# A change to a kernel

A Trainium2 kernel in raw Bass. Each change is traced through the code before it is run; then its result is given, and at the end why.

## The inputs

From the reference program:

~~~python
D_MODEL = 1024
BATCH = 1
SEQ = 1024
DEPTH = 1
HEAD_DIM = 64
N_HEADS = D_MODEL // HEAD_DIM
N_HEADS_SB = N_HEADS // 2
N_HEADS_DIL = N_HEADS - N_HEADS_SB
D_SB = N_HEADS_SB * HEAD_DIM
D_DIL = N_HEADS_DIL * HEAD_DIM
D_IN = 3 * D_SB + 3 * D_DIL
D_FF = 2816
DILATED_PATTERNS = ((128, 1), (512, 4), (2048, 16))
BLOCK = 128
ROPE_THETA = 10000.0
RMS_EPS = 1e-6
HALF_STEP = 0.5
kernel_name = 'hybrid_stickbreak_dilated_macaron'
_drawn_inputs = setup_inputs
def setup_inputs(seed: int = 0) -> dict:
    key = jax.random.key(seed)
    ks = jax.random.split(key, 16)
    def normal(k, shape, scale):
        return jax.random.normal(k, shape, jnp.float32) * scale
    def gain(k, shape):
        return 1.0 + 0.02 * jax.random.normal(k, shape, jnp.float32)
    dm, df = D_MODEL ** -0.5, D_FF ** -0.5
    return {
        'x': normal(ks[0], (BATCH, SEQ, D_MODEL), 1.0),
        'ffn1_norm': gain(ks[1], (DEPTH, D_MODEL)),
        'ffn1_w_gate': normal(ks[2], (DEPTH, D_MODEL, D_FF), dm),
        'ffn1_w_up': normal(ks[3], (DEPTH, D_MODEL, D_FF), dm),
        'ffn1_w_down': normal(ks[4], (DEPTH, D_FF, D_MODEL), df),
        'mix_norm': gain(ks[5], (DEPTH, D_MODEL)),
        'w_in': normal(ks[6], (DEPTH, D_MODEL, D_IN), dm),
        'sb_out_norm': gain(ks[7], (DEPTH, D_SB)),
        'dil_out_norm': gain(ks[8], (DEPTH, D_DIL)),
        'w_out': normal(ks[9], (DEPTH, D_MODEL, D_MODEL), dm),
        'ffn2_norm': gain(ks[10], (DEPTH, D_MODEL)),
        'ffn2_w_gate': normal(ks[11], (DEPTH, D_MODEL, D_FF), dm),
        'ffn2_w_up': normal(ks[12], (DEPTH, D_MODEL, D_FF), dm),
        'ffn2_w_down': normal(ks[13], (DEPTH, D_FF, D_MODEL), df),
        'final_norm': gain(ks[14], (D_MODEL,)),
    }
def setup_inputs(seed=0):
    import zlib
    import numpy as np
    out = dict(_drawn_inputs(seed))
    spreads = {}
    factors = {'ffn1_norm': 5.052,
     'sb_out_norm': 5.703,
     'dil_out_norm': 5.956,
     'ffn2_norm': 8.0,
     'final_norm': 2.873}
    for name, (base, spread) in spreads.items():
        noise = np.random.default_rng([zlib.crc32(name.encode()), seed]).standard_normal(out[name].shape)
        drawn = base * np.exp(spread * noise) if base else spread * noise
        out[name] = jnp.asarray(drawn.astype(out[name].dtype))
    for name, factor in factors.items():
        out[name] = (out[name] * factor).astype(out[name].dtype)
    return out
~~~

## The kernel

This version passes the check below. Parts that the changes do not touch are left out, as marked.

~~~python
from contextlib import ExitStack
import numpy as np
import concourse.bass as bass
from concourse import mybir
F32 = mybir.dt.float32
F32R = mybir.dt.float32r
ALU = mybir.AluOpType
ACT = mybir.ActivationFunctionType
P = 128
SEQ = 1024
D = 1024
DFF = 2816
HEAD = 64
HALF = 512
TT = SEQ // P
KT = D // P
CH = 2
PAIRS = 4
GROUP = D // 2
# ... lines 20 to 22 left out
class Norm:
    def __init__(self, sem, tag, b, gain, xn_hi, xn_lo):
        self.b, self.gain, self.xn_hi, self.xn_lo = b, gain, xn_hi, xn_lo
        self.square_root = sem(f"{tag}_sum_of_squares_and_root")
        self.rstd = sem(f"{tag}_rstd")
# ... lines 28 to 53 left out
    def turn(self, pe, r, bank, read=0):
        b, half, f = self.b, r // 2, 4 * (r % 2)
# ... lines 56 to 65 left out
        half, f = r // 2, 4 * (r % 2)
# ... lines 67 to 70 left out
    def lo_part(self, dve, r, bank):
        half, f = r // 2, 4 * (r % 2)
        for j in range(4):
            cols = slice(half * HALF, (half + 1) * HALF)
# ... lines 75 to 86 left out
RING = 8
# ... lines 88 to 93 left out
DOWN = ((H11, "w00", 0, True, (0, 0)), (H21, "w10", 4, True, (0, 0)), (HS2, T2_AT, 0, False, (0, 1)),
# ... lines 95 to 99 left out
def ffn_block(nc, b, sem, tag, weights, norm, next_norm, t, scratch, x_src, store, load_x=False, next_weights=None,
              final_gain=None):
    with ExitStack() as ctx:
# ... lines 103 to 150 left out
        y_added = sem(f"{tag}_y_added")
# ... lines 152 to 418 left out
        def _(dve):
# ... lines 420 to 424 left out
            def add(c, p, at, bank):
# ... lines 426 to 461 left out
            def add_down(i):
                half, cols = DOWN[i][4]
                for j in range(4):
# ... lines 465 to 467 left out
                    at = rows[:, r, cols * HALF:(cols + 1) * HALF]
# ... lines 469 to 554 left out
        def _(pe):
# ... lines 556 to 568 left out
            def gate_up(n):
# ... lines 570 to 585 left out
                hi, lo = ring(True, n % RING), ring(False, n % RING)
                for k in range(KT // 2):
                    pe.matmul(out, hi[:, k, :], x_hi[kind][:, k, :], start=(OPENS[kind] and k == 0), stop=False,
                              skip_group_check=True)
                    pe.matmul(out, hi[:, k, :], x_lo[kind][:, k, :], start=False, stop=False, skip_group_check=True)
                    last = pe.matmul(out, lo[:, k, :], x_hi[kind][:, k, :], start=False, stop=(k == KT // 2 - 1),
                                     skip_group_check=True)
                last.then_inc(product, 1)
            def down(m):
                i, c = m // NP, m % NP
                _, _, bank, opens, _ = DOWN[i]
                hi, lo = b_op(True, m), b_op(False, m)
                pe.wait_ge(op_split, m + 1)
                for j in range(4):
# ... lines 600 to 602 left out
                    pe.matmul(out, hi[:, 0, tok], hi[:, 1, :], start=(opens and c == 0), stop=False,
                              skip_group_check=True)
                    pe.matmul(out, hi[:, 0, tok], lo[:, 1, :], start=False, stop=False, skip_group_check=True)
                    last = pe.matmul(out, lo[:, 0, tok], hi[:, 1, :], start=False, stop=(c == NP - 1),
                                     skip_group_check=True)
# ... lines 608 to 629 left out
STEPS = 8
SB_KIND, DIL_KIND = 0, 1
HALVES = 6
# ... lines 633 to 646 left out
BANKS = bank_count(STEPS)
# ... lines 648 to 668 left out
    if s == STEPS - 1 and project:
        return it + (kind + 1) // 2, (kind + 1) % 2, 0
    return None
# ... lines 672 to 685 stand in the diff
    with ExitStack() as ctx:
        def sb(name, shape, dt=F32):
            return ctx.enter_context(nc.sbuf_tensor(f"heads_{name}", shape, dt))
        with ExitStack() as early:
            def until_last_run(name, shape, dt=F32):
                return early.enter_context(nc.sbuf_tensor(f"heads_{name}", shape, dt))
# ... lines 692 to 697 left out
            v_turned = until_last_run("v_feature_major", [P, HALF])
            sb_hi = [until_last_run(f"{n}_hi0", [P, SEQ], F32R) for n in "qk"]
            sb_lo = [until_last_run(f"{n}_lo0", [P, SEQ], F32R) for n in "qk"]
# ... lines 701 to 710 stand in the diff
        log_count_sb = sb("log_count", [P, SEQ])
        wt = sb("wt", [P, 4, 4, 2, P], F32R)
        o_stage = sb("o_stage", [HEAD, 2, SEQ])
        w_raw, w_hi, w_lo = [b.w_raw[:, i, :, :] for i in range(2)], b.w_hi, b.w_lo
        qk_hi = [sb_hi, [sb(f"{n}_hi1", [P, SEQ], F32R) for n in "qk"]]
        qk_lo = [sb_lo, [sb(f"{n}_lo1", [P, SEQ], F32R) for n in "qk"]]
        v_both = [sb_v, sb("v_both1", [P, TT, 2, P], F32R)]
        o_low = sb("o_low", [HEAD, 2, P])
        weight = [[b.scaled[:, 2 * s + a, :] for a in range(2)] for s in range(2)]
        row_max, neg_max, row_sum, row_inv = (sb(n, [P, 4]) for n in ("row_max", "neg_max", "row_sum", "row_inv"))
# ... lines 721 to 724 left out
        proj_ready, proj_free = sem("proj_ready"), sem("proj_free")
# ... lines 726 to 734 left out
        turned, turn_hi_done, turn_split = sem("turned"), sem("turn_hi_done"), sem("turn_split")
        out_w_loaded = [sem(f"out_w_loaded{i}") for i in range(KT // 2)]
        out_w_hi_done, out_w_gained, out_w_split = (sem(f"out_w_{n}") for n in ("hi_done", "gained", "split"))
# ... lines 738 to 748 stand in the diff
        z_banks = [b.ps[:, 2 * a:2 * a + 2, :].rearrange("p a c -> p (a c)") for a in range(2)]
        values = b.ps[:, BANK_PV, :].rearrange("p (a n c) -> p a n c", a=2, n=2)
        def n_keys(s):
# ... lines 752 to 759 left out
            k = kind + ahead
            return it + k // 2, k % 2
# ... lines 762 to 776 stand in the diff
                n = 3 * kind + piece
                slot = n % 2
                first = address(sp, (6 * it + n) * P)
                sp.wait_ge(w_split, 2 + 6 * it + n - 1)
# ... lines 781 to 808 stand in the diff
                for head in range(2):
                    for part in range(2):
                        src = head * HEAD + part * 32
                        dst = head * HEAD + (1 - part) * 32
                        sp.dma_start(rot_swap[j % 2][dst:dst + 32, :], qk_raw[j % 2][src:src + 32, :]
                                     ).then_inc(rot_swapped[j % 2], 16)
            def store_part(it, kind, part):
                cols = slice(part * HALF, (part + 1) * HALF)
                sp.wait_ge(o_copied, 1 + STEPS * run(it, kind) + 4 * part + 4)
                for head in range(2):
                    first = address(sp, kind * GROUP + it * P + head * HEAD)
                    sp.dma_start(o_dram[bass.ds(first, HEAD), cols], o_stage[:, head, cols]
                                 ).then_inc(o_stored[part], 16)
            def one_run(it, kind, project=True, more=True):
# ... lines 823 to 826 left out
                if kind1 == DIL_KIND:
# ... lines 828 to 831 left out
                if kind1 == DIL_KIND:
# ... lines 833 to 835 left out
                if more:
                    load_weights(it2, kind2, K)
# ... lines 838 to 874 stand in the diff
            sp.sem_inc(w_loaded[0], 16)
            sp.sem_inc(w_loaded[1], 16)
            load_weights(0, 0, V)
            sp.wait_ge(b.x_stored, 16 * TT)
# ... lines 879 to 883 left out
            sp.sem_inc(o_stored[0], 32)
            sp.sem_inc(o_stored[1], 32)
# ... lines 886 to 892 left out
        def _(pool):
# ... lines 894 to 900 left out
            def split_weights(it, kind, piece):
                n = 3 * kind + piece
                slot = n % 2
                pool.wait_ge(w_hi_done, 6 * it + n + 1)
                pool.tensor_tensor(w_lo[slot][:, :, :], w_raw[slot][:, :, :], w_hi[slot][:, :, :].bitcast(F32),
                                   ALU.subtract).then_inc(w_split, 1)
            def rotate_cos(it, j):
                half = PRODUCTS[j][1]
                n = ROTATED * it + j
                pool.wait_ge(proj_free, 1 + HALVES * run(it, DIL_KIND) + j + 1)
# ... lines 911 to 913 left out
            def projected_lo(it, j):
                piece, half = PRODUCTS[j]
                cols = slice(half * HALF, (half + 1) * HALF)
                pool.wait_ge(sb_hi_done, ROTATED * it + j + 1)
                pool.tensor_tensor(qk_lo[SB_KIND][piece][:, cols], qk_raw[j % 2][:, :],
                                   qk_hi[SB_KIND][piece][:, cols].bitcast(F32), ALU.subtract).then_inc(sb_split, 1)
            def step(it, kind, s):
# ... lines 921 to 933 left out
                if ENDS.get(s) == 2:
                    split_weights(it1, kind1, V)
                if more_after(it, True) and ENDS.get(s) == 3:
                    split_weights(*pair_of(it, kind, 2), Q)
            def split_out_weights(f):
                raw = out_w_raw(f)
# ... lines 940 to 972 stand in the diff
                if j == 2:
                    split_weights(0, 0, V)
# ... lines 975 to 978 left out
            with pool.Fori(0, PAIRS - 1) as it:
                one_run(it, SB_KIND)
                one_run(it, DIL_KIND)
            one_run(PAIRS - 1, SB_KIND)
            last_run()
        @block.scalar
        def _(act):
            def split_weights(it, kind, piece):
                n = 3 * kind + piece
                slot = n % 2
                act.wait_ge(w_loaded[slot], 16 * (3 * it + n // 2 + 1))
                done = {Q: -2, K: 0, V: 3}[piece]
                if not (piece != V and isinstance(it, int) and run(it, kind) == 0):
                    act.wait_ge(proj_ready, 1 + HALVES * run(it, kind) + done)
                act.activation(w_hi[slot][:, :, :], w_raw[slot][:, :, :], ACT.Copy).then_inc(w_hi_done, 1)
            def gates(it, s, a):
                nk = n_keys(s)
                keys = slice(SEQ - nk, SEQ)
                act.wait_ge(z_ready, 1 + 2 * STEPS * run(it, SB_KIND) + 2 * s + a + 1)
# ... lines 998 to 1014 left out
            def weights_hi(it, kind, s, j, v_turn):
                n = 1 + TURNS * run(it, kind) + turn_index(s, j, v_turn)
                bank = BANK_TURN + turn_index(s, j, v_turn) % 2
                act.wait_ge(pv_ready, BANKS * run(it, kind) + bank_count(s) + j + 1)
# ... lines 1019 to 1028 left out
            def projected(it, kind, j, bank=BANK_PROJ):
                piece, half = PRODUCTS[j]
                cols = slice(half * HALF, (half + 1) * HALF)
                act.wait_ge(proj_ready, 1 + HALVES * run(it, kind) + j + 1)
                if piece == V:
                    act.activation(v_turned[:, :], b.ps[:, bank, :], ACT.Copy).then_inc(proj_free, 1)
                else:
# ... lines 1036 to 1039 left out
                    act.activation(qk_raw[j % 2][:, :], b.ps[:, bank, :], ACT.Copy).then_inc(proj_free, 1)
                if piece != V and kind == SB_KIND:
                    act.wait_ge(proj_free, 1 + HALVES * run(it, kind) + j + 1)
                    act.activation(qk_hi[kind][piece][:, cols], qk_raw[j % 2][:, :], ACT.Copy).then_inc(sb_hi_done, 1)
            def split_out_weights(f):
                if f == 0:
                    act.wait_ge(proj_ready, 1 + HALVES * 2 * PAIRS)
# ... lines 1047 to 1061 stand in the diff
                act.activation(root[:, cols], b.ps[:, sums_bank(i), 0:cols.stop - cols.start], ACT.Sqrt,
                               scale=1.0 / GROUP, bias=b.eps[:, 0:1]).then_inc(root_done, 1)
            def rotated_hi(it, j):
                piece, half = PRODUCTS[j]
                act.wait_ge(rot_sum, ROTATED * it + j + 1)
                act.activation(qk_hi[DIL_KIND][piece][:, half * HALF:(half + 1) * HALF], rot_out[:, :],
                               ACT.Copy).then_inc(rot_hi_done, 1)
            def values_low(it, kind, s):
                act.wait_ge(pv_ready, 4 + BANKS * run(it, kind) + bank_count(s + 1))
                act.activation(o_low[:, :, :], values[HEAD:P, :, 0, :], ACT.Copy
                               ).then_inc(o_low_done, 1)
            def step(it, kind, s, project=True, last=False):
# ... lines 1074 to 1079 left out
                if v_turned_in(it, kind, s, project):
                    i = turn_index(s, -1, True)
                    v_hi_part(*v_turned_in(it, kind, s, project), 1 + TURNS * run(it, kind) + i, BANK_TURN + i % 2)
                for j in range(banks_of(s)):
# ... lines 1084 to 1086 left out
                    if values_done(it, kind, s, j):
                        values_low(*values_done(it, kind, s, j))
                    if ahead and not leads and j == 0:
# ... lines 1090 to 1099 stand in the diff
                    projected(it1, kind1, ENDS[s])
                if project and s == 0:
                    split_weights(it1, kind1, K)
                if project and ENDS.get(s) == 2:
# ... lines 1104 to 1116 stand in the diff
                for s in range(first, end):
                    step(it, kind, s, project, last)
            norm.hi_part(act, 2, 0)
            for j in range(HALVES):
                projected(0, 0, j, first_bank(j))
                if j == 0:
                    norm.hi_part(act, 3, 0)
# ... lines 1124 to 1139 left out
        def _(dve):
# ... lines 1141 to 1145 left out
            def masked_max(it, s, a):
# ... lines 1147 to 1149 left out
                dve.wait_ge(z_ready, 1 + 2 * STEPS * run(it, DIL_KIND) + 2 * s + a + 1)
                dve.wait_ge(turned, stage_free(it, DIL_KIND, s))
# ... lines 1152 to 1182 left out
            def v_lo_part(it, kind, half, n, bank):
                dve.wait_ge(turn_hi_done, n + 1)
                part = slice(4 * half, 4 * half + 4)
# ... lines 1186 to 1189 left out
            def values_out(it, kind, s):
                if s % 4 == 0:
                    dve.wait_ge(o_stored[s // 4], 32 * (run(it, kind) + 1))
# ... lines 1193 to 1199 left out
            def rotate(it, j):
                half = PRODUCTS[j][1]
                cols = slice(half * HALF, (half + 1) * HALF)
                n = ROTATED * it + j
                dve.wait_ge(rot_swapped[j % 2], 64 * (ROTATED // 2 * it + j // 2 + 1))
                dve.tensor_tensor(rot_swap[j % 2][:, :], rot_swap[j % 2][:, :], sin_sb[:, cols], ALU.mult).then_inc(rot_sin, 1)
                dve.wait_ge(rot_sin, n + 1)
                dve.wait_ge(rot_cos, n + 1)
                dve.tensor_tensor(rot_out[:, :], rot_out[:, :], rot_swap[j % 2][:, :], ALU.add).then_inc(rot_sum, 1)
            def rotated_lo(it, j):
                piece, half = PRODUCTS[j]
                cols = slice(half * HALF, (half + 1) * HALF)
# ... lines 1212 to 1215 left out
            def step(it, kind, s, project=True, last=False):
# ... lines 1217 to 1220 left out
                if project and kind1 == DIL_KIND and ENDS.get(s - 1, HALVES) < ROTATED:
                    rot = (it1, ENDS[s - 1])
                leads = nkind == DIL_KIND
                if ahead and leads:
                    elementwise(nit, nkind, ns, 0)
                if v_turned_in(it, kind, s, project):
# ... lines 1227 to 1232 stand in the diff
                    if ahead and not leads and j == 0:
                        elementwise(nit, nkind, ns, 0)
                    if ahead and j == (0 if leads else min(1, banks_of(s) - 1)):
                        elementwise(nit, nkind, ns, 1)
# ... lines 1237 to 1259 stand in the diff
                                         in1=norm.xn_hi[:, f, :].bitcast(F32), op0=ALU.mult, op1=ALU.subtract
                                         ).then_inc(out_w_split, 1)
            def reciprocals(i):
                cols = sums_columns(i)
# ... lines 1264 to 1283 stand in the diff
                for s in range(first, end):
                    step(it, kind, s, project, last)
            norm.lo_part(dve, 2, 0)
            for j in range(HALVES):
                if j == 0:
# ... lines 1289 to 1295 stand in the diff
                for a in range(2):
                    ones = dve.memset(stay[s][a][:, SEQ:SEQ + 1], 1.0)
            ones.then_inc(tables_ready, 1)
# ... lines 1299 to 1301 left out
            with dve.Fori(0, PAIRS - 1) as it:
                one_run(it, SB_KIND, 2)
                one_run(it, DIL_KIND)
# ... lines 1305 to 1308 left out
        def _(pe):
            def project(it, kind, u0, u1, bank=BANK_PROJ, ahead=0):
                for u in range(u0, u1):
# ... lines 1312 to 1314 left out
                    hi, lo = w_hi[n % 2], w_lo[n % 2]
                    cols = slice(half * HALF, (half + 1) * HALF)
                    out = b.ps[:, bank, :]
                    if k == 0:
                        pe.wait_ge(w_split, 2 + 6 * it + n + 1)
                        if not (ahead and j == 0):
                            pe.wait_ge(proj_free, 1 + HALVES * run(it, kind) + j - ahead)
# ... lines 1322 to 1324 left out
                    if k == KT - 1:
                        last.then_inc(proj_ready, 1)
# ... lines 1327 to 1361 left out
            def turn_weights(it, kind, s, j, v_turn):
# ... lines 1363 to 1365 left out
                pe.wait_ge(turn_split, 1 + TURNS * run(it, kind) + n - 1)
# ... lines 1367 to 1371 left out
            def turn_v(it, kind, half, bank, before):
                pe.wait_ge(proj_free, 1 + HALVES * run(it, kind) + ROTATED + half + 1)
# ... lines 1374 to 1379 left out
            def weighted_values(it, kind, s, j, v_turn):
                pe.wait_ge(turn_split, 1 + TURNS * run(it, kind) + turn_index(s, j, v_turn) + 1)
                if j == 0:
                    pe.wait_ge(o_copied, 1 + STEPS * run(it, kind) + s)
# ... lines 1384 to 1386 left out
                last.then_inc(pv_ready, 1)
            def values_behind(it, kind, s, j, n):
                bank = banks_back(it, kind, s, j, n)
                if bank:
                    it0, kind0, s0, _ = bank
                    weighted_values(*bank, not (isinstance(it0, int) and it0 == PAIRS - 1 and kind0 == DIL_KIND))
            def step(it, kind, s, proj=True, last=False):
# ... lines 1394 to 1397 left out
                if v_turned_in(it, kind, s, proj):
                    i = turn_index(s, -1, True)
                    turn_v(*v_turned_in(it, kind, s, proj), BANK_TURN + i % 2, 1 + TURNS * run(it, kind) + i - 1)
# ... lines 1401 to 1410 stand in the diff
                    out_product(IN_SLOTS)
                    values_behind(it, kind, s, banks_of(s) - 1, 1)
                    out_product(IN_SLOTS + 1)
                    values_behind(it, kind, s, banks_of(s) - 1, 0)
                    for m in range(IN_SLOTS + 2, PRODUCTS_OUT):
                        out_product(m)
# ... lines 1417 to 1461 stand in the diff
            pe.sem_inc(proj_free, 1)
            pe.sem_inc(proj_ready, 1)
            pe.sem_inc(pv_ready, 4)
# ... lines 1465 to 1467 left out
            norm.turn(pe, 2, 0)
            for j in range(HALVES):
                if j == 2:
                    pe.wait_ge(norm.lo, 16)
# ... lines 1472 to 1497 left out
    def __init__(self, sb, work=None):
        self.work = sb("work", [P, TT * D]) if work is None else work
        self.xr_hi, self.xr_lo = (sb(f"x_operands_{n}", [P, 3, 4, HALF], F32R) for n in ("hi", "lo"))
        self.wr_hi, self.wr_lo = (sb(f"w_ring_{n}", [P, 4, HALF], F32R) for n in ("hi", "lo"))
# ... lines 1502 to 1505 left out
    half = HEAD // 2
# ... lines 1507 to 1521 left out
def build(nc, a, out):
    x_dram = nc.dram_tensor("x_between", [SEQ, D], F32, kind="Internal").ap()
    o_dram = nc.dram_tensor("o_between", [D, SEQ], F32, kind="Internal").ap()
    with ExitStack() as ctx:
        def sem(name):
            return ctx.enter_context(nc.semaphore(name))
        def sb(name, shape, dt=F32):
            return ctx.enter_context(nc.sbuf_tensor(name, shape, dt))
        b = Buffers()
        b.ps = ctx.enter_context(nc.psum_tensor("banks", [P, 8, HALF], F32))
        b.ident = sb("ident_sb", [P, P])
        gains = sb("gains_sb", [P, 4, KT])
        b.eps, b.sumsq, b.root, b.rstd = sb("eps", [P, 1]), sb("sumsq", [P, TT]), sb("root", [P, TT]), sb("rstd", [P, TT])
        b.scaled = sb("scaled_rows", [P, 4, D])
        b.w_raw = sb("w_raw", [P, CH, KT, P])
        b.w_hi = [sb(f"w_hi{t}", [P, KT, P], F32R) for t in range(CH)]
        b.w_lo = [sb(f"w_lo{t}", [P, KT, P], F32R) for t in range(CH)]
        b.first_pair = [sb(f"first_{n}", [P, KT, SEQ], F32R) for n in ("hi", "lo")]
# ... lines 1540 to 1546 left out
        scratch = (nc.dram_tensor("h_operands", [NP, P, 7, HALF], F32, kind="Internal").ap(),
                   nc.dram_tensor("down_operands", [NP, P, 2, 2, HALF], F32, kind="Internal").ap())
# ... lines 1549 to 1590 left out
~~~

## The check

Each version is built for the chip and then run in the instruction-level simulator with its race detector on. The run must end, and the outputs must be finite and agree with the reference within bounds. A version can fail by a data race, a semaphore race, a deadlock, NaN or inf, wrong values, a read of memory that it has not written, or a refusal by the build. The simulator fills memory that was never written with NaN and refuses most reads of bytes that still belong to an earlier tile.

## Change 1, to the kernel above

~~~diff
--- before.py
+++ after.py
@@ -672,14 +672,19 @@
 def units_between(s, j):
     start = sum(map(sum, UNITS[:s])) + sum(UNITS[s][:j])
     return start, start + UNITS[s][j]
-OUT_TILES = 4
-OUT_SUMS = ((0, 1, 2), (3, 4), (5, 6), (7,))
-SUMS_IN_SLOT = {9: 0, 18: 1}
-SUMS_BEHIND = {15: 2, 19: 3}
-FIRST_SLOT = 10
+OUT_SUMS = ((0, 1, 2, 3), (4, 5, 6, 7), (8, 9, 10, 11), (12, 13), (14, 15))
+SUMS_IN_SLOT = {4: 0, 9: 1}
+SUMS_BEHIND = {15: 2, 19: 3, 23: 4}
+FIRST_SLOT = 5
 IN_SLOTS = BANKS - FIRST_SLOT
-TILE_IN_SLOT = {3: 0, 4: 1, 6: 2, 8: 3, 14: 4, 18: 5}
+OUT_PAIRS = TT
+W_HI_IN_SLOT = {0: (0, 1), 1: (2, 3), 9: (4, 5), 13: (6, 7)}
+W_LO_IN_SLOT = {1: (0, 1), 2: (2, 3), 10: (4, 5)}
+O_HI_IN_SLOT = {2: 0, 3: 1, 5: 2, 7: 3, 10: 4, 14: 5, 17: 6}
+O_SQUARE_IN_SLOT = {2: 0, 3: 1, 6: 2, 8: 3, 11: 4, 15: 5, 18: 6}
 PRODUCTS_OUT = 4 * TT
+def out_of(q):
+    return q // (2 * TT), q // 2 % TT, q % 2
 def slot_of(s, j):
     return bank_count(s) + j
 def heads_block(nc, outer, b, sem, norm, w_in, mask, log_count, cos, sin, o_dram, w_out, group_gain, x_dram):
@@ -701,10 +706,11 @@
             sb_v = until_last_run("v_both0", [P, TT, 2, P], F32R)
         b.x_second = outer.enter_context(nc.sbuf_tensor("x_second", [P, TT * D], F32))
         b.x = b.x_second[:, :].rearrange("p (t d) -> p t d", d=D)
-        o_raw, o_sq = [sb(f"o_raw{i}", [P, KT, P]) for i in range(2)], sb("o_sq", [P, 2, KT // 2, P])
-        o_hi = [sb(f"o_hi{i}", [P, KT, P], F32R) for i in range(2)] + b.w_hi
-        o_lo = [sb(f"o_lo{i}", [P, KT, P], F32R) for i in range(2)] + b.w_lo
-        o_fold = sb("o_fold", [P, OUT_TILES, 2, P])
+        o_raw = [b.w_raw[:, i, :, :] for i in range(2)] + [sb(f"o_raw{i}", [P, KT, P])[:, :, :] for i in range(2)]
+        o_sq = sb("o_sq", [P, 2, KT // 2, P])
+        o_hi = b.w_hi + [sb(f"o_hi{i}", [P, KT, P], F32R) for i in range(2)]
+        o_lo = b.w_lo + [sb(f"o_lo{i}", [P, KT, P], F32R) for i in range(2)]
+        o_fold = sb("o_fold", [P, 4, 2, P])
         sb("pad", [P, 64])
         unit = sb("ones", [P, 1])
         root, rstd = sb("root", [P, 2 * TT]), sb("rstd", [P, 2 * TT])
@@ -738,11 +744,12 @@
         pv_ready, o_low_done, o_low_sum, o_copied = (
             sem("pv_ready"), sem("o_low_done"), sem("o_low_sum"), sem("o_copied"))
         o_stored = [sem(f"o_stored{h}") for h in range(2)]
-        o_loaded = [sem(f"out_o_loaded{i}") for i in range(2)]
-        x_loaded = [sem(f"out_x_loaded{t}") for t in range(TT // 2)]
+        out_w_late = sem("out_w_late_split")
+        o_loaded = [sem(f"out_o_loaded{i}") for i in range(4)]
+        x_loaded = [sem(f"out_x_loaded{half}") for half in range(2)]
         o_hi_done, o_split, o_squared = sem("out_o_hi_done"), sem("out_o_split"), sem("out_o_squared")
         o_halved, o_folded, x_stored = sem("out_o_halved"), sem("out_o_folded"), sem("out_x_stored")
-        ones_set, sums_ready, root_done, rstd_done = (sem(f"out_{n}") for n in ("ones", "sums", "root", "rstd"))
+        sums_ready, root_done, rstd_done = (sem(f"out_{n}") for n in ("sums", "root", "rstd"))
         y_ready, y_added = sem("out_y_ready"), sem("out_y_added")
         block = ctx.enter_context(nc.Block())
         BANK_PV, BANK_TURN, BANK_PROJ = 4, 5, 7
@@ -762,15 +769,18 @@
         def run(it, kind):
             return 2 * it + kind
         BANK_OUT, BANK_SUM = 7, 3
-        def out_bank(m):
-            return BANK_OUT if m < IN_SLOTS else m % 3
+        def out_bank(q):
+            return BANK_OUT if q < IN_SLOTS else q % 3
         def sums_bank(i):
-            return BANK_OUT if i == 0 else BANK_SUM
+            return BANK_OUT if i < 2 else BANK_SUM
         def sums_columns(i):
-            first = 2 * OUT_SUMS[i][0]
-            return slice(first, first + 2 * len(OUT_SUMS[i]))
+            return slice(OUT_SUMS[i][0], OUT_SUMS[i][-1] + 1)
         def out_w_raw(f):
-            return (b.w_raw[:, f, :, :].rearrange("p k c -> p (k c)") if f < 2 else b.x[:, f, :])
+            return (b.x[:, KT // 2 + f, :] if f < 4 else b.w_raw[:, f % 2, :, :].rearrange("p k c -> p (k c)"))
+        def raw_of(n):
+            return n if n < 4 else 2 + n % 2
+        def tile_part(t):
+            return slice(t % 2 * 4, t % 2 * 4 + 4)
         @block.sync
         def _(sp):
             def load_weights(it, kind, piece):
@@ -781,28 +791,30 @@
                 sp.dma_start(w_raw[slot][:, :, :], w_in[bass.ds(first, P), :].rearrange(
                     "p (k c) -> p k c", k=KT)).then_inc(w_loaded[slot], 16)
             def load_out_weights(i):
-                to = b.w_raw[:, :, :, :].rearrange("p t k c -> p t (k c)") if i == 0 else b.x[:, 2 * i:2 * i + 2, :]
+                to = b.x[:, 4 + 2 * i:6 + 2 * i, :] if i < 2 else b.w_raw[:, :, :, :].rearrange("p t k c -> p t (k c)")
                 sp.dma_start(to, w_out[2 * i * P:2 * (i + 1) * P, :].rearrange("(t p) d -> p t d", p=P)
                              ).then_inc(out_w_loaded[i], 16)
             def load_x(pair):
                 sp.dma_start(b.x[:, 2 * pair:2 * pair + 2, :], x_dram[2 * pair * P:2 * (pair + 1) * P, :].rearrange(
-                    "(t p) d -> p t d", p=P)).then_inc(x_loaded[pair], 16)
-            def load_o(t):
-                if t >= 2:
-                    sp.wait_ge(o_split, t - 1)
-                    sp.wait_ge(o_squared, t - 1)
-                sp.dma_start(o_raw[t % 2][:, 0:KT - 1, :], o_dram[0:D - P, t * P:(t + 1) * P].rearrange(
-                    "(f p) c -> p f c", p=P)).then_inc(o_loaded[t % 2], 16)
+                    "(t p) d -> p t d", p=P)).then_inc(x_loaded[pair // 2], 16)
+            def load_o(n):
+                group, pair = n // 4, n % 4
+                if n >= 4:
+                    sp.wait_ge(o_split, n - 1)
+                    sp.wait_ge(o_squared, n - 1)
+                features = KT // 2 - group
+                for t in (2 * pair, 2 * pair + 1):
+                    sp.dma_start(o_raw[raw_of(n)][:, t % 2 * 4:t % 2 * 4 + features, :],
+                                 o_dram[group * GROUP:group * GROUP + features * P, t * P:(t + 1) * P].rearrange(
+                                     "(f p) c -> p f c", p=P)).then_inc(o_loaded[raw_of(n)], 16)
             def last_features(t):
-                if t >= 2:
-                    sp.wait_ge(o_split, t - 1)
-                    sp.wait_ge(o_squared, t - 1)
+                n = 4 + t // 2
                 sp.wait_ge(o_copied, 1 + STEPS * run(PAIRS - 1, DIL_KIND) + t + 1)
                 for head in range(2):
-                    sp.dma_start(o_raw[t % 2][head * HEAD:(head + 1) * HEAD, KT - 1, :],
-                                 o_stage[:, head, t * P:(t + 1) * P]).then_inc(o_loaded[t % 2], 16)
+                    sp.dma_start(o_raw[raw_of(n)][head * HEAD:(head + 1) * HEAD, t % 2 * 4 + 3, :],
+                                 o_stage[:, head, t * P:(t + 1) * P]).then_inc(o_loaded[raw_of(n)], 16)
             def store_x(t):
-                sp.wait_ge(y_added, 4 * t + 4)
+                sp.wait_ge(y_added, 2 * TT + 2 * t + 2)
                 sp.dma_start(x_dram[t * P:(t + 1) * P, :], b.x[:, t, :]).then_inc(x_stored, 16)
             def swap_halves(it, kind, j):
                 sp.wait_ge(proj_free, 1 + HALVES * run(it, kind) + j + 1)
@@ -838,37 +850,36 @@
                     store_part(it, kind, 1)
             def last_run():
                 sp.wait_ge(w_split, 2 + 6 * PAIRS)
-                load_out_weights(0)
+                sp.wait_ge(o_stored[0], 32 * 2 * PAIRS)
+                load_o(0)
+                load_o(1)
                 sp.wait_ge(sb_weights, 2 * STEPS * PAIRS)
                 sp.wait_ge(rot_split, 1 + ROTATED * PAIRS)
-                for i in range(1, KT // 2):
-                    load_out_weights(i)
+                load_out_weights(0)
+                load_out_weights(1)
                 load_x(0)
+                load_x(1)
                 store_part(PAIRS - 1, SB_KIND, 1)
                 sp.wait_ge(pv_ready, 4 + BANKS * run(PAIRS - 1, DIL_KIND))
-                for part in range(2):
-                    sp.wait_ge(o_stored[part], 32 * 2 * PAIRS)
-                load_o(0)
-                load_o(1)
+                sp.wait_ge(o_stored[1], 32 * 2 * PAIRS)
+                load_o(2)
+                load_o(3)
+                sp.wait_ge(out_w_split, 4)
+                load_x(2)
+                load_x(3)
+                sp.wait_ge(o_split, 2)
+                sp.wait_ge(o_squared, 2)
+                load_out_weights(2)
+                load_o(4)
                 last_features(0)
                 last_features(1)
-                for t in range(2, 4):
-                    load_o(t)
-                    last_features(t)
-                load_o(4)
-                sp.wait_ge(out_w_split, KT)
-                for pair in range(1, TT // 2):
-                    load_x(pair)
-                load_o(5)
-                last_features(4)
-                last_features(5)
-                store_x(0)
-                load_o(6)
-                last_features(6)
-                store_x(1)
-                load_o(7)
-                last_features(7)
-                for t in range(2, TT):
+                sp.wait_ge(out_w_split, 6)
+                load_out_weights(3)
+                for n in range(5, OUT_PAIRS):
+                    load_o(n)
+                    last_features(2 * (n - 4))
+                    last_features(2 * (n - 4) + 1)
+                for t in range(TT):
                     store_x(t)
             sp.sem_inc(w_split, 4)
             sp.sem_inc(w_hi_done, 2)
@@ -940,33 +951,31 @@
                 pool.wait_ge(out_w_hi_done, f + 1)
                 pool.tensor_tensor(raw, raw, group_gain[:, f:f + 1].to_broadcast([P, D]), ALU.mult
                                    ).then_inc(out_w_gained, 1)
-                pool.wait_ge(out_w_gained, f // 2 + 1)
+                pool.wait_ge(out_w_gained, f - 5)
                 pool.tensor_tensor(norm.xn_lo[:, f, :], raw, norm.xn_hi[:, f, :].bitcast(F32), ALU.subtract
-                                   ).then_inc(out_w_split, 1)
-            def result_tile(t):
-                pool.wait_ge(o_hi_done, t + 1)
-                pool.tensor_tensor(o_lo[t % OUT_TILES][:, :, :], o_raw[t % 2][:, :, :],
-                                   o_hi[t % OUT_TILES][:, :, :].bitcast(F32), ALU.subtract).then_inc(o_split, 1)
-                pool.wait_ge(o_squared, t + 1)
+                                   ).then_inc(out_w_late, 1)
+            def result_pair(n):
+                pool.wait_ge(o_hi_done, n + 1)
+                pool.tensor_tensor(o_lo[n % 4][:, :, :], o_raw[raw_of(n)], o_hi[n % 4][:, :, :].bitcast(F32),
+                                   ALU.subtract).then_inc(o_split, 1)
+                pool.wait_ge(o_squared, n + 1)
                 pool.tensor_tensor(o_sq[:, :, 0:2, :], o_sq[:, :, 0:2, :], o_sq[:, :, 2:4, :], ALU.add
                                    ).then_inc(o_halved, 1)
-                pool.wait_ge(o_halved, t + 1)
-                if t >= OUT_TILES:
-                    pool.wait_ge(sums_ready, 1 if t < 7 else 2)
-                pool.tensor_tensor(o_fold[:, t % OUT_TILES, :, :], o_sq[:, :, 0, :], o_sq[:, :, 1, :], ALU.add
+                pool.wait_ge(o_halved, n + 1)
+                if n >= 4:
+                    pool.wait_ge(sums_ready, 1 if n < 6 else 2)
+                pool.tensor_tensor(o_fold[:, n % 4, :, :], o_sq[:, :, 0, :], o_sq[:, :, 1, :], ALU.add
                                    ).then_inc(o_folded, 1)
             def one_run(it, kind):
                 for s in range(STEPS):
                     step(it, kind, s)
             def last_run():
-                split_out_weights(0)
-                split_out_weights(2)
-                result_tile(0)
-                split_out_weights(4)
-                result_tile(1)
+                for n in range(5):
+                    result_pair(n)
                 split_out_weights(6)
-                for t in range(2, TT):
-                    result_tile(t)
+                split_out_weights(7)
+                for n in range(5, OUT_PAIRS):
+                    result_pair(n)
             for j in range(HALVES):
                 if j < ROTATED:
                     projected_lo(0, j)
@@ -1047,15 +1056,29 @@
                 act.wait_ge(out_w_loaded[f // 2], 16)
                 act.activation(norm.xn_hi[:, f, :], out_w_raw(f), ACT.Copy, scale=group_gain[:, f:f + 1]
                                ).then_inc(out_w_hi_done, 1)
-            def result_tile(t):
-                act.wait_ge(o_loaded[t % 2], 48 * (t // 2 + 1))
-                if t >= OUT_TILES:
-                    act.wait_ge(y_ready, 4 * (t - OUT_TILES + 1))
-                act.activation(o_hi[t % OUT_TILES][:, :, :], o_raw[t % 2][:, :, :], ACT.Copy).then_inc(o_hi_done, 1)
-                if t > 0:
-                    act.wait_ge(o_folded, t)
-                act.activation(o_sq[:, :, :, :].rearrange("p g f c -> p (g f) c"), o_raw[t % 2][:, :, :], ACT.Square
+            def result_hi(n):
+                act.wait_ge(o_loaded[raw_of(n)], 32 if n < 4 else 32 + 96 * (n // 2 - 1))
+                if n == 0:
+                    act.wait_ge(proj_ready, 1 + HALVES * 2 * PAIRS)
+                if n >= 4:
+                    act.wait_ge(y_ready, 4 * (n - 3))
+                act.activation(o_hi[n % 4][:, :, :], o_raw[raw_of(n)], ACT.Copy).then_inc(o_hi_done, 1)
+            def result_square(n):
+                if n == 0:
+                    act.wait_ge(pv_ready, 4 + BANKS * run(PAIRS - 1, DIL_KIND))
+                else:
+                    act.wait_ge(o_folded, n)
+                act.activation(o_sq[:, :, :, :].rearrange("p g f c -> p (g f) c"), o_raw[raw_of(n)], ACT.Square
                                ).then_inc(o_squared, 1)
+            def out_behind_slot(slot):
+                for f in W_HI_IN_SLOT.get(slot, ()):
+                    split_out_weights(f)
+                if slot in O_HI_IN_SLOT:
+                    result_hi(O_HI_IN_SLOT[slot])
+                if slot in O_SQUARE_IN_SLOT:
+                    result_square(O_SQUARE_IN_SLOT[slot])
+                if slot in SUMS_IN_SLOT:
+                    roots(SUMS_IN_SLOT[slot])
             def roots(i):
                 cols = sums_columns(i)
                 act.wait_ge(sums_ready, i + 1)
@@ -1090,10 +1113,8 @@
                         elementwise(nit, nkind, ns, 0)
                     if ahead and j == (0 if leads else min(1, banks_of(s) - 1)):
                         elementwise(nit, nkind, ns, 1)
-                    if last and slot_of(s, j) in TILE_IN_SLOT:
-                        result_tile(TILE_IN_SLOT[slot_of(s, j)])
-                    if last and slot_of(s, j) in SUMS_IN_SLOT:
-                        roots(SUMS_IN_SLOT[slot_of(s, j)])
+                    if last:
+                        out_behind_slot(slot_of(s, j))
                 if project and kind1 == DIL_KIND and ENDS.get(s - 1, HALVES) < ROTATED:
                     rotated_hi(it1, ENDS[s - 1])
                 if project and ends_before(s, banks_of(s)):
@@ -1104,13 +1125,10 @@
                     split_weights(it1, kind1, V)
                 if more_after(it, project) and ENDS.get(s) == 3:
                     split_weights(*pair_of(it, kind, 2), Q)
-                if last and 2 * s < KT:
-                    split_out_weights(2 * s)
-                    split_out_weights(2 * s + 1)
                 if last and s == STEPS - 1:
                     values_low(it, kind, s)
-                    result_tile(6)
-                    result_tile(7)
+                    result_hi(7)
+                    result_square(7)
                     for i in sorted(SUMS_BEHIND.values()):
                         roots(i)
             def one_run(it, kind, first=0, end=STEPS, project=True, last=False):
@@ -1227,6 +1245,8 @@
                     i = turn_index(s, -1, True)
                     v_lo_part(*v_turned_in(it, kind, s, project), 1 + TURNS * run(it, kind) + i, BANK_TURN + i % 2)
                 for j in range(banks_of(s)):
+                    if last:
+                        out_in_slot(slot_of(s, j))
                     weights_lo(it, kind, s, j, project)
                     if values_done(it, kind, s, j):
                         values_out(*values_done(it, kind, s, j))
@@ -1237,23 +1257,22 @@
                     if j == min(ROTATE_BEHIND, banks_of(s) - 1) and rot:
                         rotate(*rot)
                     if last:
-                        behind_slot(slot_of(s, j))
+                        for f in W_LO_IN_SLOT.get(slot_of(s, j), ()):
+                            split_out_weights(f)
                 if ahead and nkind == DIL_KIND:
                     normalize(nit, ns, 0)
                     normalize(nit, ns, 1)
                 if rot:
                     rotated_lo(*rot)
-                if last and 0 < s <= KT // 2:
-                    split_out_weights(2 * s - 1)
                 if last and s == STEPS - 1:
-                    for m in range(IN_SLOTS, IN_SLOTS + 2):
-                        add_product(m)
+                    for q in range(IN_SLOTS, IN_SLOTS + 2):
+                        add_product(q)
                     values_out(it, kind, s)
-                    for m in range(IN_SLOTS + 2, PRODUCTS_OUT):
+                    for q in range(IN_SLOTS + 2, PRODUCTS_OUT):
                         for i in SUMS_BEHIND.values():
-                            if m == 4 * OUT_SUMS[i][0]:
+                            if q == 2 * OUT_SUMS[i][0]:
                                 reciprocals(i)
-                        add_product(m)
+                        add_product(q)
             def split_out_weights(f):
                 dve.wait_ge(out_w_hi_done, f + 1)
                 dve.scalar_tensor_tensor(out=norm.xn_lo[:, f, :], in0=out_w_raw(f), scalar=group_gain[:, f:f + 1],
@@ -1264,20 +1283,20 @@
                 dve.wait_ge(root_done, i + 1)
                 dve.reciprocal(rstd[:, cols], root[:, cols]).then_inc(rstd_done, 1)
                 dve.wait_ge(rstd_done, i + 1)
-            def add_product(m):
-                t, half, group = m // 4, m % 4 // 2, m % 2
+            def add_product(q):
+                group, t, half = out_of(q)
                 at = b.x[:, t, half * HALF:(half + 1) * HALF]
-                if m % 8 == 0:
-                    dve.wait_ge(x_loaded[t // 2], 16)
-                dve.wait_ge(y_ready, m + 1)
+                if q % 8 == 0 and group == 0:
+                    dve.wait_ge(x_loaded[t // 4], 32)
+                dve.wait_ge(y_ready, q + 1)
                 if group == 1:
-                    dve.wait_ge(y_added, m)
-                dve.scalar_tensor_tensor(out=at, in0=b.ps[:, out_bank(m), :],
-                                         scalar=rstd[:, 2 * t + group:2 * t + group + 1], in1=at,
+                    dve.wait_ge(y_added, q - 2 * TT + 1)
+                dve.scalar_tensor_tensor(out=at, in0=b.ps[:, out_bank(q), :],
+                                         scalar=rstd[:, TT * group + t:TT * group + t + 1], in1=at,
                                          op0=ALU.mult, op1=ALU.add).then_inc(y_added, 1)
-            def behind_slot(slot):
-                if slot in SUMS_IN_SLOT:
-                    reciprocals(SUMS_IN_SLOT[slot])
+            def out_in_slot(slot):
+                if slot - 1 in SUMS_IN_SLOT:
+                    reciprocals(SUMS_IN_SLOT[slot - 1])
                 if slot >= FIRST_SLOT:
                     add_product(slot - FIRST_SLOT)
             def one_run(it, kind, first=0, end=STEPS, project=True, last=False):
@@ -1289,7 +1308,7 @@
                     norm.lo_part(dve, 3, 0)
                 if j == 4:
                     v_lo_part(0, 0, 0, 0, BANK_TURN + 1)
-            dve.memset(unit[:, :], 1.0).then_inc(ones_set, 1)
+            dve.memset(unit[:, :], 1.0)
             dve.wait_ge(tables_loaded, 16 * 4)
             dve.tensor_copy(mask_r[:, :, :], mask_f[:, :, :])
             for s in range(2):
@@ -1401,10 +1420,12 @@
                 for j in range(banks_of(s)):
                     if proj:
                         project(it1, kind1, *units_between(s, j))
-                    if last:
-                        in_slot(slot_of(s, j))
+                    if last and slot_of(s, j) >= FIRST_SLOT:
+                        out_product(slot_of(s, j) - FIRST_SLOT)
                     turn_weights(it, kind, s, j, proj)
                     values_behind(it, kind, s, j, 2)
+                    if last and slot_of(s, j) in SUMS_IN_SLOT:
+                        sums(SUMS_IN_SLOT[slot_of(s, j)])
                 if proj:
                     project(it1, kind1, *units_between(s, banks_of(s)))
                 if last and s == STEPS - 1:
@@ -1417,45 +1438,43 @@
                         if m in SUMS_BEHIND:
                             sums(SUMS_BEHIND[m])
             def sums(i):
-                if i == 0:
-                    pe.wait_ge(ones_set, 1)
                 if i == 1:
+                    pe.wait_ge(y_added, min(SUMS_IN_SLOT) + 1)
+                if i == 2:
                     pe.wait_ge(dil_max, 2 * STEPS * PAIRS)
-                if i > 1:
+                if i > 2:
                     pe.wait_ge(root_done, i)
-                pe.wait_ge(o_folded, OUT_SUMS[i][-1] + 1)
-                for n, t in enumerate(OUT_SUMS[i]):
-                    for group in range(2):
-                        c = 2 * n + group
-                        last = pe.matmul(b.ps[:, sums_bank(i), c:c + 1], o_fold[:, t % OUT_TILES, group, :], unit[:, :],
-                                         start=(c == 0), stop=True, skip_group_check=True)
+                pe.wait_ge(o_folded, OUT_SUMS[i][-1] // 2 + 1)
+                for c, column in enumerate(OUT_SUMS[i]):
+                    last = pe.matmul(b.ps[:, sums_bank(i), c:c + 1], o_fold[:, column // 2 % 4, column % 2, :],
+                                     unit[:, :], start=(c == 0), stop=True, skip_group_check=True)
                 last.then_inc(sums_ready, 1)
-            def out_product(m):
-                t, half, group = m // 4, m % 4 // 2, m % 2
+            def out_product(q):
+                group, t, half = out_of(q)
                 cols = slice(half * HALF, (half + 1) * HALF)
-                hi, lo = o_hi[t % OUT_TILES], o_lo[t % OUT_TILES]
-                out = b.ps[:, out_bank(m), :]
-                if m == 0:
-                    pe.wait_ge(out_w_split, KT)
+                hi, lo = (part[t // 2][:, tile_part(t), :] for part in (o_hi, o_lo))
+                out = b.ps[:, out_bank(q), :]
+                if q == 0:
+                    pe.wait_ge(out_w_split, 4)
                     pe.wait_ge(root_done, 1)
-                elif m < IN_SLOTS:
-                    pe.wait_ge(y_added, m)
-                if m == IN_SLOTS:
+                elif q < IN_SLOTS:
+                    pe.wait_ge(y_added, q)
+                    if q == 5:
+                        pe.wait_ge(root_done, 2)
+                if q == IN_SLOTS:
                     pe.wait_ge(dil_max, 2 * STEPS * PAIRS)
-                if m >= IN_SLOTS + 3:
-                    pe.wait_ge(y_added, m - 2)
-                pe.wait_ge(o_split, t + 1)
+                if q >= IN_SLOTS + 3:
+                    pe.wait_ge(y_added, q - 2)
+                if q == 2 * TT:
+                    pe.wait_ge(out_w_split, 6)
+                    pe.wait_ge(out_w_late, 2)
+                pe.wait_ge(o_split, 4 * group + t // 2 + 1)
                 for i in range(KT // 2):
                     f = group * (KT // 2) + i
-                    pe.matmul(out, hi[:, f, :], norm.xn_hi[:, f, cols], start=(i == 0), stop=False)
-                    pe.matmul(out, hi[:, f, :], norm.xn_lo[:, f, cols], start=False, stop=False)
-                    last = pe.matmul(out, lo[:, f, :], norm.xn_hi[:, f, cols], start=False, stop=(i == KT // 2 - 1))
+                    pe.matmul(out, hi[:, i, :], norm.xn_hi[:, f, cols], start=(i == 0), stop=False)
+                    pe.matmul(out, hi[:, i, :], norm.xn_lo[:, f, cols], start=False, stop=False)
+                    last = pe.matmul(out, lo[:, i, :], norm.xn_hi[:, f, cols], start=False, stop=(i == KT // 2 - 1))
                 last.then_inc(y_ready, 1)
-            def in_slot(slot):
-                if slot in SUMS_IN_SLOT:
-                    sums(SUMS_IN_SLOT[slot])
-                if slot >= FIRST_SLOT:
-                    out_product(slot - FIRST_SLOT)
             def one_run(it, kind, first=0, end=STEPS, proj=True, last=False):
                 for s in range(first, end):
                     step(it, kind, s, proj, last)
~~~

### Trace

1. The hunks in order.
- Constants: `OUT_SUMS` becomes five groups of columns. `SUMS_IN_SLOT = {4: 0, 9: 1}`, `SUMS_BEHIND = {15: 2, 19: 3, 23: 4}`, `FIRST_SLOT = 5`. There are new slot tables and `out_of(q)`.
- Buffers: the first two `o_raw` are views of `b.w_raw`; `o_hi`/`o_lo` begin with `b.w_hi`/`b.w_lo`; `o_fold` still has 4 entries.
- Semaphores: `out_w_late` is added, `o_loaded` has 4, `x_loaded` has 2, and `ones_set` goes.
- Helpers: `sums_bank` gives bank 7 for i<2, else bank 3. `out_w_raw`, `raw_of` and `tile_part` are changed or added.
- SP: the loaders and `last_run` are reordered.
- Pool: `result_pair`, with splits of out weights 6 and 7 only.
- ACT: `result_hi`, `result_square`, `out_behind_slot`, and the tail `roots`.
- DVE: `out_in_slot`, splits 0 to 5, and the tail loop over q.
- PE: products in slots from 5, sums after `values_behind`, and new `sums` and `out_product`.

2. Number of slots. `slot_of(s, j)` is `bank_count(s) + j` and `IN_SLOTS = BANKS - FIRST_SLOT`. The body of `bank_count` is left out, but it can be bounded. In the passing version `TILE_IN_SLOT` has `18: 5` and `SUMS_IN_SLOT` has `18: 1`. Tile 5 is converted on ACT only through that entry, so slot 18 exists. `values_low` waits for `4 + BANKS * run + bank_count(s + 1)` against one `pv_ready` increment per bank, so slots run from 0 to `BANKS - 1` and BANKS is at least 19. The new table repeats this with `O_SQUARE_IN_SLOT` `18: 6`. Two heads with s+1 key blocks, four blocks to a bank and rounded up per step, would give 20. So IN_SLOTS is at least 14, probably 15.

3. `o_raw` over `w_raw`: can a load overwrite weights still in use? SP first runs `sp.wait_ge(w_split, 2 + 6 * PAIRS)`, and load_o(0) and load_o(1) follow it. Late weights enter `w_raw` only after `o_split` 2 and `o_squared` 2, when pairs 0 and 1 have been read. Weights 6 and 7 replace 4 and 5 after `out_w_split` 6, which DVE reaches by splitting 0 to 5. Closed.

4. `o_loaded` counts. Pair n<4 gets two DMAs, 32. Pair 4 uses raw 2: 32 earlier, 32 for its three-feature loads, and 64 from four `last_features` DMAs, total 128. The wait is 32 + 96 × (4//2 − 1) = 128. Pair 6 needs 224, and the formula gives 32 + 96 × 2 = 224. All earlier increments are required each time, so no partial count passes. Closed.

5. `b.x` reuse. Weights 0 to 3 sit in `b.x[:, 4:8]`. `load_x(2)` and `load_x(3)` wait `out_w_split` 4. `load_x(0)` and `load_x(1)` write rows 0 to 3. `x_loaded[half]` is awaited at 32, both DMAs. Closed.

6. First sums. ACT squares pair 0 in slot 2 and pair 1 in slot 3; Pool folds both. PE issues `sums(0)` at the end of slot 4, waiting `o_folded` 2. ACT runs `roots(0)`, and product 0 in slot 5 waits `root_done` 1. DVE calls `reciprocals(0)` in slot 5 before its add. Sums 1 come after product 4 in slot 9 and wait `y_added` 5, so bank 7 is drained. Product 5 waits `root_done` 2, so the roots have been read from bank 7. Columns 0 to 7 serve q 0 to 15. These close.

7. Middle of the pair chain. `result_hi(4)` in slot 10 waits `y_ready` 4, products 0 to 3, issued in slots 5 to 8. Those are the readers of `o_hi[0]`. `o_fold` entries 0 and 1 are rewritten by pairs 4 and 5 after `sums_ready` 1, and entries 2 and 3 by pairs 6 and 7 after `sums_ready` 2. These close as well.

8. Tail on PE. The unchanged lines are `out_product(IN_SLOTS)`, then `out_product(IN_SLOTS + 1)`, then `for m in range(IN_SLOTS + 2, PRODUCTS_OUT): out_product(m)`, and only inside this loop stands `if m in SUMS_BEHIND: sums(SUMS_BEHIND[m])`. Does m reach 15, the key for sums 2? With BANKS 20 the loop starts at 17; with 19 it starts at 16. A start at 15 would need BANKS 18, which step 2 excludes. Before the change IN_SLOTS was five smaller, the loop began at 12 (BANKS 20), and 15 was met. Now `sums(2)` has no call: the in-slot path covers only values 0 and 1.

9. Consequence. `sums_ready` gets one increment per `sums` call, so it stands at 2 after slot 9. ACT ends with `for i in sorted(SUMS_BEHIND.values()): roots(i)`, that is 2, 3, 4, and `roots(2)` waits `act.wait_ge(sums_ready, i + 1)` = 3. PE reaches m = 19 and calls `sums(3)`, which, since i > 2, first runs `pe.wait_ge(root_done, i)` = 3. `root_done` is 2. ACT waits for a third sums, and PE will issue its next one only after a third root. Neither ends, so products 20 onward are never issued.

10. Could something stop the run earlier? DVE's tail calls `reciprocals(i)` when `q == 2 * OUT_SUMS[i][0]`, which is 16 for i = 2. If the loop starts at 17, `add_product(16)` runs before it without reciprocals and reads `rstd` column 8 unwritten under that name. `rstd` is allocated after the `early` stack closes, so its bytes may lie over older buffers whose contents are finite; the full layout is left out. If the loop starts at 16, DVE instead waits on `root_done` 3 and joins the hang. The unwritten read is thus possible, and the hang is met for every allowed BANKS.

11. Remaining places. Product 16 waits `out_w_split` 6 and `out_w_late` 2. Pool supplies the latter after result_pair(4), with ACT converting 6 and 7 in slot 13. SP loads them after `out_w_split` 6, and DVE splits 4 and 5 in slot 10, so this chain advances. Removing `ones_set` leaves no printed wait just for the ones; `sums` on PE comes long after, behind chains through DVE (`tables_ready` is incremented after the memset), so the visible order is plausible. The growth in space is small, since `o_raw`, `o_hi` and `o_lo` keep their numbers of own tiles.

12. Weighing. The lost `sums(2)` follows from the printed loop bound and the key 15, and it leaves PE and ACT waiting on each other on every schedule. The read of `rstd` column 8 could be flagged sooner, but that depends on layout. The forecast is a hang, with a reported unwritten read or NaN as the second possibility.

Verdict before the run: it deadlocks (chance of passing: 3 in 100).

### Result

The version read memory that it had not written, or went out of bounds.

~~~text
RuntimeError: Attempt to read data for sbuf tensor heads_rstd (id: 59) accessed memory that's potentially conflicting with
  - ffn1_x_operands_lo (line 1569, 
~~~

## Trying a fix

Steps 8 and 10 found it: heads_rstd is read at column 8 by add_product(16) before reciprocals(2), whose sums(2) is never issued. The message names ffn1_x_operands_lo, likely an earlier owner of those bytes, and is cut after line 1569. Product 17 and add 16 are in-loop places.

~~~diff
--- before.py
+++ after.py
@@ -675,5 +675,5 @@
 OUT_SUMS = ((0, 1, 2, 3), (4, 5, 6, 7), (8, 9, 10, 11), (12, 13), (14, 15))
 SUMS_IN_SLOT = {4: 0, 9: 1}
-SUMS_BEHIND = {15: 2, 19: 3, 23: 4}
+SUMS_BEHIND = {17: 2, 19: 3, 23: 4}
 FIRST_SLOT = 5
 IN_SLOTS = BANKS - FIRST_SLOT
@@ -1266,8 +1266,7 @@
                     rotated_lo(*rot)
                 if last and s == STEPS - 1:
-                    for q in range(IN_SLOTS, IN_SLOTS + 2):
-                        add_product(q)
+                    add_product(IN_SLOTS)
                     values_out(it, kind, s)
-                    for q in range(IN_SLOTS + 2, PRODUCTS_OUT):
+                    for q in range(IN_SLOTS + 1, PRODUCTS_OUT):
                         for i in SUMS_BEHIND.values():
                             if q == 2 * OUT_SUMS[i][0]:
~~~

PE meets key 17 after both last `values_behind` calls; products 16 and 17 need no add that waits on sums 2. DVE copies the last values before add 16, so ACT can finish `result_hi(7)` and `result_square(7)`, then `roots(2)`; `reciprocals(2)` precedes add 16. Product 19 then gets `y_added` 17. Banks and buffers stay the same. The remaining risk is a second fault in the tail that the early stop hid. Chance of passing: 80 in 100.

The patched version passed the check.

The run bears out that the keyed steps were skipped, and it now ends with agreeing values; the patched version was not run on a chip. The patch cures: PE issues `sums(2)` after product 17, and DVE calls `reciprocals(2)` before add 16. It gives up only the place of add 16 before `values_out`. The second hunk is what puts add 16 in DVE's loop; without it that add runs ahead of the loop. Neither hunk was run alone, and `BANKS` rests on a left-out body.

## Why change 1 failed

A column may be read only after its writer, and a step keyed to a loop index runs only if the loop reaches that index. Before the change IN_SLOTS was 10 and both tail loops began at 12, so PE's key 15 and DVE's m = 20 for sums 2 were met.

By the code a chip would be harmed: stale factors would enter `b.x`, then PE and ACT would wait on each other (not run).

The trace in hindsight. Step 10 reached the deciding place and mis-weighed it. It called the unwritten read "possible" and left it to layout: "its bytes may lie over older buffers whose contents are finite".

The check as stated refuses bytes of an earlier tile and fills memory never written with NaN, so finite old contents could not rescue column 8, whose only printed writer is `reciprocals`.

Step 2's "probably 15" holds: its sum, 1+1+2+2+3+3+4+4, is 20, and with 14 DVE would wait in `reciprocals(2)` before add 16, so the reported read rules 14 out. Step 12 ranked the hang first: it granted that the read "could be flagged sooner" but did not use the counts. The printed `pe.wait_ge(y_added, q - 2)` orders them: product 19, issued just before `sums(3)`, needs 17 adds, so `add_product(16)` always runs first. Step 10's "the hang is met for every allowed BANKS" is therefore false in this check: with BANKS 20 the read stops the run before the hang.

Steps 8 and 9 are right about the lost `sums(2)` and the PE and ACT cycle.

To carry over. When a schedule is shifted and its steps are keyed by loop index, check every key against the new range of its loop on each engine. Where a skipped step causes both an unwritten read and a hang, use the semaphore counts to see which comes first.
